# A change to a kernel

A Trainium2 kernel in raw Bass. Each change is traced through the code before it is run; then its result is given, and at the end why.

## The inputs

From the reference program:

~~~python
D_MODEL = 1024
BATCH = 1
SEQ = 256
DEPTH = 2
DEC_BATCH = 8
DEC_SEQ = 4
PAST_LEN = 256
PAGE_SIZE = 128
HEAD_DIM = 64
H_A = 8
H_B = 8
KV_B = 2
G_B = H_B // KV_B
H_IDX = 8
D_IDX = 64
MOBA_BLOCK = 256
MOBA_TOPK = 3
DSA_TOPK = 256
NUM_BUCKETS = 32
MAX_DISTANCE = 128
D_CONV = D_MODEL
CONV_W = 3
N_GROUPS = 4
EXPERTS_PER_GROUP = 8
N_EXPERTS = N_GROUPS * EXPERTS_PER_GROUP
EXPERT_TOPK = 2
D_EXPERT = D_MODEL // 2
EXPERT_ROWS = 128
MOBA_Q_CHUNK = 32
DSA_Q_CHUNK = 128
LN_EPS = 1e-5
N_ATTN_LAYERS = (DEPTH + 1) // 2
N_CONV_LAYERS = DEPTH // 2
ATTN_COLS = (H_A * HEAD_DIM, H_A * HEAD_DIM, H_A * HEAD_DIM,
             H_B * HEAD_DIM, KV_B * HEAD_DIM, KV_B * HEAD_DIM,
             H_IDX * D_IDX, D_IDX, H_IDX)
ATTN_SPLITS = tuple(int(s) for s in np.cumsum(ATTN_COLS)[:-1])
ATTN_IN = sum(ATTN_COLS)
ATTN_OUT = (H_A + H_B) * HEAD_DIM
kernel_name = 'hybrid_moba_dsa_shortconv_hmoe_step'
F32 = jnp.float32
~~~

The reference program's inputs, by name, type and shape:

~~~text
x_prompt: float32 [1, 256, 1024]
x_sample: float32 [8, 4, 1024]
cache_k_a: float32 [1, 20, 128, 8, 64]
cache_v_a: float32 [1, 20, 128, 8, 64]
cache_k_b: float32 [1, 20, 128, 2, 64]
cache_v_b: float32 [1, 20, 128, 2, 64]
cache_k_idx: float32 [1, 20, 128, 64]
state_conv: float32 [1, 8, 2, 1024]
page_table: int32 [8, 2]
rel_bias: float32 [32, 16]
w_attn_in: float32 [1, 1024, 2888]
w_attn_out: float32 [1, 1024, 1024]
w_conv_in: float32 [1, 1024, 3072]
conv_w: float32 [1, 3, 1024]
w_conv_out: float32 [1, 1024, 1024]
w_router_group: float32 [2, 1024, 4]
b_router_group: float32 [2, 4]
w_router_expert: float32 [2, 1024, 32]
b_router_expert: float32 [2, 32]
w_exp_gate: float32 [2, 32, 1024, 512]
w_exp_up: float32 [2, 32, 1024, 512]
w_exp_down: float32 [2, 32, 512, 1024]
ln_g: float32 [2, 2, 1024]
ln_b: float32 [2, 2, 1024]
~~~

## The kernel

This version passes the check below. Parts that the changes do not touch are left out, as marked.

~~~python
import math
from contextlib import ExitStack
import numpy as np
import concourse.bass as bass
from concourse import mybir
F32 = mybir.dt.float32
I32 = mybir.dt.int32
U32 = mybir.dt.uint32
ALU = mybir.AluOpType
ACT = mybir.ActivationFunctionType
AX = mybir.AxisListType
D = 1024
DC = D // 128
SEQ = 256
DEC_B, DEC_T = 8, 4
NS = DEC_B * DEC_T
NTOK = SEQ + NS
TILES = [(0, 128), (128, 128), (256, NS)]
STEPS = (0, 2, 1)
DEPTH = 2
ALPHA = (2 * DEPTH) ** 0.25
EPS = 1e-5
PAST, PAGE = 256, 128
N_PAGES = PAST // PAGE
NK_S = PAST + DEC_T
HD, HA, HB, KVB, HI = 64, 8, 8, 2, 8
HEADS = HA + HB
TOPK_P = 64
TOPK_S = 65
ROUNDS_P = TOPK_P // 8
ROUNDS_S = -(-TOPK_S // 8)
PADS_S = ROUNDS_S * 8 - TOPK_S
IDX_SCALE = 1.0 / math.sqrt(64 * HI)
QK_SCALE = 1.0 / math.sqrt(HD)
NEG, TAKEN = -1e30, -3e38
NE, NG, EPG, FE = 32, 4, 8, 512
FC = FE // 128
CAP = 64
PASSES = -(-NTOK // CAP)
SLOTS = PASSES * NE * CAP
DIST0 = PAST + DEC_T - 1
TABLE_W = 388
W_BLOCKS = [(2304, 512), (2816, 72), (0, 512), (512, 512), (1024, 512), (1536, 512), (2048, 256)]
QA, KA, QB, KB, QI, KI, KBS = 0, 4, 8, 12, 13, 17, 18
PROJ = ([(0, 128 * c, 128, QI + c, None, None) for c in range(4)]
# ... lines 46 to 51 left out
P_KI, P_IDX, P_VA, P_KB, P_END = 5, 8, 18, 24, 27
P_MOBA = 19
PROJ_END = [sum(1 for p in PROJ if p[0] <= k) for k in range(len(W_BLOCKS))]
C_ID, C_TRI, C_ONE, C_IOTA, C_STAY = 0, 128, 256, 384, 512
C_REP, C_PAT, C_HM, C_NEW, C_OH = 512, 768, 832, 840, 904
C_END = C_OH + TABLE_W
# ... lines 58 to 83 left out
def build(nc, t):
    with ExitStack() as ctx:
        build_in(nc, t, ctx)
def build_in(nc, t, ctx):
    def sem(name):
        return ctx.enter_context(nc.semaphore(name))
    TOTAL = 53200
    mem = ctx.enter_context(nc.sbuf_tensor("mem", [128, TOTAL], F32))
    def region(lo, hi):
        at = [lo]
        def take(*dims):
            n = int(np.prod(dims))
            a = mem[:, at[0]:at[0] + n]
            at[0] += n + n % 2
            assert at[0] <= hi, (lo, hi, at[0])
            names = "abcd"[:len(dims)]
            if len(dims) > 1:
                sizes = {x: d for x, d in zip(names[:-1], dims)}
                a = a.rearrange("p (" + " ".join(names) + ") -> p " + " ".join(names), **sizes)
            return a
        return take
    SLOT = 3 * DC * FE
    S0 = TOTAL - 3 * SLOT
    WORK = 9536
    common = region(0, WORK)
    CST = common(C_STAY)
    X = common(3, D)
    XT = common(DC, NTOK)
    LNP = common(2, D)
    WR = common(DEPTH, DC, NG + NE)
    RBI = common(DEPTH, NG + NE)
    SLOTI, SLOTQ, TOKI, IDXC, FLAG = common(6), common(6), common(2, 3, 2), common(2), common(2)
    TOKF, IDXG, IDXY, HITS = common(3, 2), common(NE // 2), common(NE // 2), common(NE // 2)
    ZERO = common(2 * SLOTS // 128)
    NEGH, L8, GT, GATE, EF, RK, QQ, SLOTF = common(1), common(8), common(6), common(6), common(6), common(6), common(6), common(6)
    TOP8, GIX, EIX, GSUM, RR, DEN = common(8), common(8), common(8), common(3), common(3), common(3)
    HOT, HOTK, LG, PEN, RANKT = common(3, NE), common(6, NE), common(NG + NE), common(NG), common(2, NE)
    STATS, MV, VE, RSTD = common(12), common(3, 2), common(3), common(3)
    XT_BANKS, LG_BANKS, RK_BANKS = (5, 6), (0, 4, 2), (7, 1, 3)
    ID, TRI, ONE = CST[:, C_ID:C_ID + 128], CST[:, C_TRI:C_TRI + 128], CST[:, C_ONE:C_ONE + 128]
    IOTA, IOTA_PAIR = CST[:, C_IOTA:C_IOTA + NE], CST[:, C_IOTA:C_IOTA + 2 * CAP]
    slots = [mem[:, S0 + k * SLOT:S0 + (k + 1) * SLOT] for k in range(3)]
    WG = [s[:, 0:4096].rearrange("p (c f) -> p c f", c=DC) for s in slots]
    WU = [s[:, 4096:8192].rearrange("p (c f) -> p c f", c=DC) for s in slots]
    WD = [s[:, 8192:12288].rearrange("p (c n) -> p c n", c=FC) for s in slots]
    slot0 = region(S0, S0 + SLOT)
    WOUT, V, KTOK = slot0(DC, D), slot0(3, 648), slot0(3, 704)
    att = region(S0 + SLOT, TOTAL)
    WIN = [att(DC, 512) for _ in range(3)]
    att_rest = region(S0 + 2 * SLOT, TOTAL)
    QKVT, BM = att_rest(19, NTOK), att_rest(17, 256)
    PB, COMB = att_rest(5, 256), att_rest(4, 256)
    YT = XT
    sample = region(S0 + SLOT, S0 + SLOT + 3 * 4096)
    KRAW = [sample(N_PAGES, 704) for _ in range(2)]
    KTB = [sample(6, NK_S) for _ in range(2)]
    over_bm = region(S0 + 2 * SLOT + 19 * NTOK, TOTAL)
    VRAW = [sample(N_PAGES, 640) for _ in range(2)] + [over_bm(N_PAGES, 640) for _ in range(4)] + [a[:, :, 0:640] for a in KRAW]
    KRAW.append(over_bm(N_PAGES, 704))
    OM = region(S0 + SLOT + 2 * N_PAGES * 704, S0 + 2 * SLOT)(2, 2, 512)
    QAS, QBS, QIS, PT = sample(4, DEC_B, 32), sample(DEC_B, 32), sample(DEC_B, 32), sample(4, 3, 128)
    RIS = [sample(NK_S) for _ in range(2)]
    work = region(WORK, S0)
    PTB, SELM, ACC, RELU = work(2, 2, 128), work(2, 256), work(2, 256), work(4, 256)
    YA = RELU
    SBIAS, SMASK, PS4, SCS = work(2, NK_S), work(NK_S), work(4, NK_S), work(NK_S + PADS_S)
    AC = work(C_END - C_STAY)
    TAB, RB = work(TABLE_W), work(17)
    MX, SUM, RIN = work(32), work(32), work(32)
    SMX, SSUM, SRIN, MX8, WVT, WV, WM, PGT, PN = work(4), work(4), work(4), work(8), work(8), work(2), work(2, 32), work(16), work(4, 32)
    REP, PAT, HM, NEW, OH = (AC[:, a - C_STAY:b - C_STAY] for a, b in (
        (C_REP, C_PAT), (C_PAT, C_HM), (C_HM, C_NEW), (C_NEW, C_OH), (C_OH, C_END)))
    NYP = 2
    moe = region(WORK, S0)
    HID, HT, YP, OHP = moe(2, FE), moe(2, FC, CAP), moe(NYP, D), moe(2, 3, 2 * CAP)
    XROW = moe(2, D)
    XG = XROW[:, 0, :]
    XT2 = XT.rearrange("p c n -> p (c n)")
    XGT = [a.rearrange("p (c n) -> p c n", c=DC) for a in (XT2[:, 0:DC * 2 * CAP], XT2[:, DC * 2 * CAP:2 * DC * 2 * CAP])]
    YG = region(WORK, S0)(6, D)
    WC = [slots[2 * (k // 3)][:, 4096 * (k % 3):4096 * (k % 3 + 1)].rearrange("p (c n) -> p c n", c=DC) for k in range(6)]
    WCO = region(S0 + SLOT, TOTAL)(DC, D)
    ULT = region(S0 + SLOT + 8192, TOTAL)(D)
    cv = region(WORK, S0)
    ZT, UB, HSB, CB = cv(DC, NTOK), cv(2, SEQ + 2 + DEC_B * 6), cv(2, NTOK), cv(2, NTOK)
    behind_yg = region(WORK + 6 * D, S0)
    SCT, UL = behind_yg(DC, 19), behind_yg(DC, 18)
    SCW = X[NS:NS + 19, 2, :]
    bank = [ctx.enter_context(nc.psum_tensor(f"bank{i}", [128, 512], F32)) for i in range(8)]
    SHIFTS = 16
    N_BIAS = 128 // SHIFTS + 9
    table_d = nc.dram_tensor("bias_table", [SHIFTS, 17, TABLE_W], F32).ap()
    ROW0, ROW1, NROWS, NOWHERE = 2 * NTOK + 1, 1, 3 * NTOK + 1, 4 * NTOK + 1
    xrows_d = [nc.dram_tensor(f"x_rows{i}", [NTOK, D], F32).ap() for i in range(DEPTH)]
    slot_tok_d = [nc.dram_tensor(f"slot_token{i}", [SLOTS, 2], I32).ap() for i in range(DEPTH)]
    yrows_d = [nc.dram_tensor(f"y_rows{i}", [NROWS, D], F32).ap() for i in range(DEPTH)]
    def token_rows(table, k, lo, n):
        if k == 0:
            return table[ROW0 + lo:ROW0 + lo + n]
        return table[ROW1:ROW1 + 2 * NTOK].rearrange("(t two) d -> t two d", two=2)[lo:lo + n, 0, :]
# ... lines 184 to 188 left out
    xT_psum, xT_evac, proj_psum, proj_evac = (sem(n) for n in ("xT_psum", "xT_evac", "proj_psum", "proj_evac"))
# ... lines 190 to 195 left out
    kt_psum, kt_evac, k_new, q_zero, q_cut, smp_S, smp_Sevac, smp_relu = (
        sem(n) for n in ("kt_psum", "kt_evac", "k_new", "q_zero", "q_cut", "smp_S", "smp_Sevac", "smp_relu"))
# ... lines 198 to 216 left out
    def linker(eng, own):
        n = [0]
        def link(ins):
            n[0] += 1
            ins.then_inc(own, 1)
            eng.wait_ge(own, n[0])
        return link
    def wait(eng, s, value):
        if isinstance(value, int) and value <= 0:
            return
        eng.wait_ge(s, value)
    def number(i, u):
        return 6 * i + u
    ORDER = [(2, 1, 0), (0, 2, 1)]
    def slot_of(layer, u):
        return ORDER[layer][u % 3]
    def slot_loads(layer, i, u):
        before = sum(1 for e in range(layer * NE) if slot_of(0, e) == slot_of(layer, u))
        return 16 * (before + 2 * i + u // 3 + 1)
    def store_count(layer, q):
        return 16 * (layer * (NPAIR // NYP) + q // NYP + 1)
    NPAIR = NE // 2
    def row_loads(layer, q):
        return 16 * (layer * (NPAIR // 2) + q // 2 + 1)
    AHEAD, NP, NSB = 4, 5, 2
    S_BANKS = (0, 1)
    def proj_bank(g):
        return 4 + g % 4 if g < P_MOBA else 6 + g % 2
# ... lines 245 to 249 left out
    def load_batch(eng, b, caches, buf, done):
        for pg in range(N_PAGES):
            page = eng.value_load(PGT[0:1, b * N_PAGES + pg:b * N_PAGES + pg + 1].bitcast(I32), min_val=0, max_val=n_phys - 1)
            for cache, lo, n in caches:
                eng.dma_start(buf[:, pg, lo:lo + n], cache[page]).then_inc(done, 16)
# ... lines 255 to 259 left out
    def _(sp):
# ... lines 261 to 264 left out
        for k, (lo, n) in enumerate(W_BLOCKS):
# ... lines 266 to 271 left out
        def load_ln(k):
            sp.dma_start(LNP[:, 0, :], t["ln_g"][k // 2, k % 2].partition_broadcast(128)).then_inc(ld_ln, 16)
            sp.dma_start(LNP[:, 1, :], t["ln_b"][k // 2, k % 2].partition_broadcast(128)).then_inc(ld_ln, 16)
        load_ln(0)
        sp.wait_ge(proj_evac, len(PROJ))
        sp.dma_start(t["new_v_a_prompt"].rearrange(flat).rearrange(tiled, p=128), V[:, 0:2, 0:512]).then_inc(st_rows, 16)
        sp.dma_start(t["new_v_b_prompt"].rearrange(flat).rearrange(tiled, p=128), V[:, 0:2, 512:640]).then_inc(st_rows, 16)
# ... lines 279 to 290 left out
        sp.dma_start(t["new_k_idx_sample"].rearrange("l b t d -> (l b t) d"), KTOK[0:NS, 2, 640:704]).then_inc(st_rows, 16)
        for b in range(2, DEC_B):
            wait(sp, kt_psum, 3 * (b - 2))
            if b == 2:
                sp.wait_ge(att_Oevac, HEADS // 2)
            load_batch(sp, b, k_caches, KRAW[b % 3], ld_k[b % 3])
        for b in range(6, DEC_B):
            sp.wait_ge(kt_psum, 3 * (b + 1))
            load_batch(sp, b, v_caches, VRAW[b], ld_v)
        sp.wait_ge(st_rows, 160)
        def load_gate_up(layer, e):
            i, u = e // 6, e % 6
            k = slot_of(layer, u)
            if e >= 3:
                sp.wait_ge(gu_psum, NE * layer + e - 2)
            sp.dma_start(WG[k], t["w_exp_gate"][layer, e].rearrange("(p c) f -> p c f", c=DC)).then_inc(ld_wg[k], 16)
            sp.dma_start(WU[k], t["w_exp_up"][layer, e].rearrange("(p c) f -> p c f", c=DC)).then_inc(ld_wu[k], 16)
        def load_down(layer, e):
            i, u = e // 6, e % 6
            k = slot_of(layer, u)
            if e >= 3:
                sp.wait_ge(dn_psum, NE * layer + e - 2)
            sp.dma_start(WD[k], t["w_exp_down"][layer, e].rearrange("(c p) n -> p c n", p=128)).then_inc(ld_wd[k], 16)
        def load_expert(layer, e):
            load_gate_up(layer, e)
            load_down(layer, e)
# ... lines 317 to 340 left out
        def load_outputs(layer):
            for k in range(NYP):
                sp.wait_ge(st_y[k], store_count(layer, NPAIR - NYP + k))
            for j in range(6):
                i = STEPS[j // 2]
                lo, n = TILES[i]
                sp.dma_start(YG[0:n, j, :], token_rows(yrows_d[layer], j % 2, lo, n)).then_inc(ld_y[j], 16)
# ... lines 348 to 354 left out
        def load_conv(half, parts=range(3)):
            for part in parts:
                lo = part * D + half * 512
                sp.dma_start(WC[3 * half + part], w_cv[:, :, lo:lo + 512]).then_inc(ld_wc[half], 16)
# ... lines 359 to 383 left out
        sp.wait_ge(st_out, 80)
    @block.gpsimd
    def _(pool):
        nc.gpsimd.memset(ZERO.bitcast(I32), NOWHERE).then_inc(zero_set, 1)
        nc.gpsimd.memset(NEGH, -0.5).then_inc(zero_set, 1)
        pool.wait_ge(zero_set, 2)
        nc.gpsimd.memset(TOKF, 1.0)
        for k, (row, step) in enumerate(((ROW0, 1), (ROW1, 2))):
            nc.gpsimd.iota(TOKI[:, k, :, 0].bitcast(I32), pattern=[[128, 3]], base=0, channel_multiplier=1)
            last = nc.gpsimd.iota(TOKI[:, k, :, 1].bitcast(I32), pattern=[[128 * step, 3]], base=row, channel_multiplier=step)
        last.then_inc(zero_set, 1)
        pool.wait_ge(zero_set, 3)
        nc.gpsimd.tensor_scalar(TOKF[:, :, 0], TOKI[:, 0, :, 0].bitcast(I32), float(-2 * NTOK), None, ALU.add).then_inc(zero_set, 1)
        def skew(offset, dims):
            return bass.AP(tensor=table_d.tensor, offset=offset, ap=dims)
        pitch = 17 * TABLE_W
        pool.wait_ge(ld_win[2], 16)
        pool.wait_ge(st_tab, 32)
        for a in range(128 // SHIFTS):
            rows = slice(SHIFTS * a, SHIFTS * (a + 1))
            pool.dma_start(BM[rows], skew(DIST0 - 128 - SHIFTS * a, [[pitch - 1, SHIFTS], [TABLE_W, 17], [1, 256]])).then_inc(ld_bias, 16)
        for q in range(4):
            for g in range(2):
                pool.dma_start(SBIAS[32 * q:32 * q + 32, g, :],
                               skew(DIST0 - PAST + 8 * g * TABLE_W, [[TABLE_W, 8], [pitch - 1, 4], [1, NK_S]])).then_inc(ld_bias, 16)
        pool.dma_start(SMASK[0:NS, :], skew(DIST0 - PAST + 16 * TABLE_W, [[0, 8], [pitch - 1, 4], [1, NK_S]])).then_inc(ld_bias, 16)
        for layer in range(DEPTH):
            pool.dma_start(slot_tok_d[layer].rearrange("(p n) o -> p (n o)", p=128), ZERO.bitcast(I32)).then_inc(st_zero, 16)
        for i in range(DEPTH):
            pool.dma_start(WR[:, i, :, 0:NG], t["w_router_group"][i].rearrange("(c p) n -> p c n", p=128)).then_inc(ld_small, 16)
            pool.dma_start(WR[:, i, :, NG:NG + NE], t["w_router_expert"][i].rearrange("(c p) n -> p c n", p=128)).then_inc(ld_small, 16)
            pool.dma_start(RBI[:, i, 0:NG], t["b_router_group"][i].partition_broadcast(128)).then_inc(ld_small, 16)
            pool.dma_start(RBI[:, i, NG:NG + NE], t["b_router_expert"][i].partition_broadcast(128)).then_inc(ld_small, 16)
        for u in range(2 * HB):
            h, qt = HA + u // 2, u % 2
            n = 128 * (qt + 1)
            if u == 0:
                pool.wait_ge(ld_bias, 16 * N_BIAS)
            pool.wait_ge(sel_ready, qt + 1)
            wait(pool, att_scored, 2 * HA + u - 3)
            nc.gpsimd.tensor_tensor(COMB[:, u % 4, 0:n], BM[:, h, 256 - n:256] if qt == 0 else BM[:, h, 0:n],
                                    SELM[:, qt, 0:n], ALU.add).then_inc(comb_ready, 1)
        pool.wait_ge(proj_evac, len(PROJ))
        for b in range(DEC_B):
            lo = SEQ + DEC_T * b
            wait(pool, smp_S, b - 1)
            nc.gpsimd.tensor_copy(KTB[b % 2][:, 0:4, PAST:NK_S], QKVT[:, KA:KA + 4, lo:lo + DEC_T])
            nc.gpsimd.tensor_copy(KTB[b % 2][:, 4, PAST:NK_S], QKVT[:, KB, lo:lo + DEC_T])
            nc.gpsimd.tensor_copy(KTB[b % 2][0:64, 5, PAST:NK_S], QKVT[0:64, KI, lo:lo + DEC_T]).then_inc(k_new, 1)
            if b == 1:
                pool.wait_ge(ld_pt, 16)
                pool.wait_ge(att_Oevac, HEADS // 2)
                for v in range(2, 6):
                    load_batch(pool, v, v_caches, VRAW[v], ld_v_pool)
        def rstd(k):
            for j, i in enumerate(STEPS):
                n = TILES[i][1]
                pool.wait_ge(ln_stat, 3 * k + j + 1)
                nc.gpsimd.tensor_tensor(RSTD[0:n, i:i + 1], VE[0:n, i:i + 1], NEGH[0:n], ALU.pow).then_inc(ln_rstd, 1)
        def experts(layer):
            base = NE * layer
            s = more[layer]
            pool.wait_ge(ln_done, 6 * layer + 3)
            nc.gpsimd.memset(XROW, 0.0).then_inc(zero_set, 1)
            pool.wait_ge(zero_set, 5 + layer)
            pool.wait_ge(st_x, 48 * (layer + 1))
            def gather(q):
                Q = NPAIR * layer + q
                pool.wait_ge(ix_ready, Q + 1)
                wait(pool, xg_T, Q - 1)
                pool.indirect_dma_start(
                    out=XROW[:, q % 2, :], out_offset=None, in_=xrows_d[layer],
                    in_offset=bass.IndirectOffsetOnAxis(ap=IDXG[:, q:q + 1].bitcast(I32), axis=0),
                    bounds_check=NTOK - 1, oob_is_err=False).then_inc(xr_ld[q % 2], 16)
            def scatter(q):
                pool.wait_ge(y_evac, base + 2 * q + 2)
                pool.indirect_dma_start(
                    out=yrows_d[layer], out_offset=bass.IndirectOffsetOnAxis(ap=IDXY[:, q:q + 1].bitcast(I32), axis=0),
                    in_=YP[:, q % NYP, :], in_offset=None,
                    bounds_check=NROWS - 1, oob_is_err=False).then_inc(st_y[q % NYP], 16)
            LAG = 3
# ... lines 465 to 473 left out
            with pool.If(full > 0):
# ... lines 475 to 480 left out
                with pool.Fori(1, PASSES) as r:
                    with pool.Fori(0, NE) as e:
# ... lines 483 to 486 left out
                        pool.indirect_dma_start(
                            out=XG[0:CAP, :], out_offset=None, in_=xrows_d[layer],
                            in_offset=bass.IndirectOffsetOnAxis(ap=IDXC[0:CAP, 0:1].bitcast(I32), axis=0),
                            bounds_check=NTOK - 1, oob_is_err=False).then_inc(s["gath"], 16)
                        pool.wait_ge(s["y"], n + 1)
                        pool.sem_inc(pool_passed, 1)
# ... lines 493 to 506 left out
    def _(act):
        def copy(out, in_):
            return nc.scalar.copy(out, in_)
        def silu(out, in_):
            return nc.scalar.activation(out, in_, ACT.Silu)
        act.wait_ge(rb_zero, 1)
        act.dma_start(RB[0:32, 0:16], t["rel_bias"]).then_inc(ld_rb, 16)
        act.dma_start(PGT[0:1, :].bitcast(I32), t["page_table"].rearrange("(o b) n -> o (b n)", o=1)).then_inc(ld_pt, 16)
        def evac_xT(k, steps=range(3)):
            for j in steps:
                lo, n = TILES[STEPS[j]]
                for half in range(2):
                    act.wait_ge(xT_psum, 6 * k + 2 * j + half + 1)
                    copy(XT[:, 4 * half:4 * half + 4, lo:lo + n],
                         bank[XT_BANKS[half]][:, :].rearrange("p (c n) -> p c n", c=4)[:, :, 0:n]).then_inc(xT_evac, 1)
        def route(layer):
            for j, i in enumerate(STEPS):
                lo, rows = TILES[i]
                act.wait_ge(ln_done, 6 * layer + j + 1)
                act.dma_start(xrows_d[layer][lo:lo + rows], X[0:rows, i, :]).then_inc(st_x, 16)
                evac_xT(2 * layer + 1, [j])
                m, n = 3 * layer + j, TILES[i][1]
                act.wait_ge(ro_top, 2 * m + 1)
                nc.scalar.activation(L8[0:n, 0:NG], L8[0:n, 0:NG], ACT.Exp, bias=GT[0:n, 0:1],
                                     accum_out=GSUM[0:n, i:i + 1]).then_inc(ro_exp, 1)
                act.wait_ge(ro_top, 2 * m + 2)
                nc.scalar.activation(RR[0:n, i:i + 1], TOP8[0:n, 1:2], ACT.Exp, bias=GT[0:n, 1:2]).then_inc(ro_exp, 1)
        evac_xT(0)
        def store_table():
            act.wait_ge(tab_psum, 1)
            copy(TAB[0:17, :], bank[7][0:17, 0:TABLE_W]).then_inc(tab_sb, 1)
            act.wait_ge(tab_sb, 1)
            for lo, n in ((0, 16), (16, 1)):
                act.dma_start(table_d[:, lo:lo + n, :].rearrange("p h n -> h p n"),
                              TAB[lo:lo + n, :].unsqueeze(1).to_broadcast([n, SHIFTS, TABLE_W])).then_inc(st_tab, 16)
        def evac_proj(g):
            _, _, n, chunk, tile, col = PROJ[g]
            act.wait_ge(proj_psum, g + 1)
            src = bank[proj_bank(g)]
            if (tile, n) == (2, 512):
                for r in range(4):
                    last = copy(V[0:NS, 2, n // 4 * r:n // 4 * (r + 1)], src[NS * r:NS * r + NS, 0:n // 4])
                last.then_inc(proj_evac, 1)
            elif chunk is None:
                rows = TILES[tile][1]
                copy(V[0:rows, tile, col:col + n], src[0:rows, 0:n]).then_inc(proj_evac, 1)
            elif chunk == KB:
                copy(QKVT[:, KB, :], src[:, 0:NTOK])
                copy(QKVT[0:64, KBS, :], src[64:128, 0:NTOK])
                copy(QKVT[64:128, KBS, :], src[0:64, 0:NTOK]).then_inc(proj_evac, 1)
            elif chunk == KI:
                copy(QKVT[0:64, KI, :], src[0:64, 0:NTOK])
                copy(QKVT[64:128, KI, :], src[0:64, 0:NTOK]).then_inc(proj_evac, 1)
            else:
                copy(QKVT[:, chunk, :], src[:, 0:NTOK]).then_inc(proj_evac, 1)
        def relu_idx(i):
            n = 128 * (i // HI + 1)
            act.wait_ge(idx_psum, i + 1)
            wait(act, idx_acc, i - 3)
            nc.scalar.activation(RELU[:, i % 4, 0:n], bank[i % 4][:, 0:n], ACT.Relu).then_inc(idx_relu, 1)
        def exps(u):
            n = 128 * (u % 2 + 1)
            act.wait_ge(att_scored, u + 1)
            nc.scalar.activation(PB[:, u % NP, 0:n], PB[:, u % NP, 0:n], ACT.Exp, bias=MX[:, u:u + 1], scale=-1.0,
                                 accum_out=SUM[:, u:u + 1]).then_inc(att_exp, 1)
        def evac_T(u):
            act.wait_ge(att_T, u + 1)
            wait(act, att_O, u - 1)
            copy(PTB[:, u % 2, 0:u % 2 + 1, :], bank[2 + u % 2][:, 0:128 * (u % 2 + 1)].rearrange("p (a b) -> p a b", b=128)).then_inc(att_Tevac, 1)
        def unit(u):
            evac_T(u)
            if u + AHEAD < 2 * HEADS:
                exps(u + AHEAD)
            if u % 4 == 3:
                act.wait_ge(att_O, u + 1)
                y = YA[:, u // 4, :] if u < 2 * HA else YT[:, u // 4, 0:SEQ]
                copy(y, bank[4 + (u // 4) % 2][:, 0:SEQ]).then_inc(att_Oevac, 1)
        for g in range(P_MOBA):
            evac_proj(g)
# ... lines 586 to 621 left out
        for mixer in range(2):
            act.wait_ge(smp_yT, mixer + 1)
            copy(YT[:, 4 * mixer:4 * mixer + 4, SEQ:NTOK],
                 bank[4 + mixer][:, 0:4 * NS].rearrange("p (c n) -> p c n", c=4)).then_inc(smp_y, 1)
        def experts(layer):
            base = NE * layer
            def gathered(i, v):
                Q = base // 2 + 3 * i + v
                v = (3 * i + v) % 2
                act.wait_ge(xg_T, Q + 1)
                wait(act, gu_psum, 2 * Q - 2)
                for half in range(2):
                    last = copy(XGT[v][:, 4 * half:4 * half + 4, :],
                                bank[half][:, 0:8 * CAP].rearrange("p (c n) -> p c n", c=4))
                last.then_inc(xg_evac, 1)
            def output(i, u):
                e = number(i, u)
                E, k, q = base + e, u % 2, e // 2
                act.wait_ge(dn_psum, E + 1)
                wait(act, st_y[q % NYP], store_count(layer, q) - 16)
                for half in range(2):
                    last = copy(YP[CAP * k:CAP * k + CAP, q % NYP, 512 * half:512 * half + 512],
                                bank[6 + k][CAP * half:CAP * half + CAP, :])
                last.then_inc(y_evac, 1)
            def step(i, u, before, nxt):
                E, k = base + number(i, u), u % 2
                act.wait_ge(gu_psum, E + 1)
                wait(act, ht_T, E - 1)
                silu(HID[CAP:2 * CAP, k, :], bank[2 + k][0:CAP, :]).then_inc(silu_done, 1)
                if nxt is not None:
                    gathered(*nxt)
                if before is not None:
                    output(*before)
# ... lines 655 to 688 left out
        for j in range(DC):
            k = j % 2
            act.wait_ge(cv_psum, 3 * j + 1)
            wait(act, cv_u, j - 1)
            copy(HSB[:, k, :], bank[3 * k][:, 0:NTOK]).then_inc(cv_h, 1)
        act.wait_ge(cv_lT, 1)
        copy(ULT[0:18, 0:512], bank[6][0:18, :])
# ... lines 696 to 699 left out
    def _(dve):
        link = linker(dve, dve_own)
        V_ = nc.vector
# ... lines 703 to 705 left out
        def evac_ktok(g):
            dve.wait_ge(ktok_psum, g + 1)
            i, part = g // 2, g % 2
            n = TILES[i][1]
            lo, cols = (0, 512) if part == 0 else (512, 192)
            V_.tensor_copy(KTOK[0:n, i, lo:lo + cols], bank[6 + g % 2][0:n, 0:cols]).then_inc(ktok_evac, 1)
# ... lines 712 to 722 left out
        def select_top(scores, rounds, rows):
            for _ in range(rounds):
                link(V_.max(MX8[0:rows, :], scores))
                link(V_.match_replace(scores, MX8[0:rows, :], scores, TAKEN))
        def select_prompt(r):
            qt = r // ROUNDS_P
            n = 128 * (qt + 1)
            acc = ACC[:, qt, 0:n]
            if r % ROUNDS_P == 0:
                link(V_.scalar_tensor_tensor(acc, acc, IDX_SCALE, BM[:, 16, 128:256] if qt == 0 else BM[:, 16, :], ALU.mult, ALU.add))
            select_top(acc, 1, 128)
            if r % ROUNDS_P == ROUNDS_P - 1:
                V_.tensor_scalar(SELM[:, qt, 0:n], acc, TAKEN / 2, NEG, ALU.is_ge, ALU.mult).then_inc(sel_ready, 1)
        def score(u):
            h, qt = u // 2, u % 2
            n = 128 * (qt + 1)
            dve.wait_ge(att_S, u + 1)
            wait(dve, att_T, u - NP + 1)
            if h < HA:
                bias = BM[:, h, 128:256] if qt == 0 else BM[:, h, :]
            else:
                dve.wait_ge(comb_ready, u - 2 * HA + 1)
                bias = COMB[:, u % 4, 0:n]
            V_.tensor_tensor_reduce(PB[:, u % NP, 0:n], bank[S_BANKS[u % NSB]][:, 0:n], bias, -QK_SCALE, 3e38,
                                    ALU.add, ALU.min, MX[:, u:u + 1]).then_inc(att_scored, 1)
        def norm(u):
            n = 128 * (u % 2 + 1)
            dve.wait_ge(att_exp, u + 1)
            link(V_.reciprocal(RIN[:, u:u + 1], SUM[:, u:u + 1]))
            V_.tensor_scalar(PB[:, u % NP, 0:n], PB[:, u % NP, 0:n], RIN[:, u:u + 1], None, ALU.mult).then_inc(att_p, 1)
        for r in range(2 * ROUNDS_P):
            select_prompt(r)
        for u in range(AHEAD):
            score(u)
        for u in range(2 * HEADS):
            norm(u)
            if u + AHEAD < 2 * HEADS:
                score(u + AHEAD)
            if u % 2 == 1 and u > 2 * HA and (u - 2 * HA) // 2 < 6:
                evac_ktok((u - 2 * HA) // 2)
        V_.memset(QAS, 0.0)
        V_.memset(QBS, 0.0).then_inc(q_zero, 1)
        dve.wait_ge(q_zero, 1)
        for h in range(HA):
            p, c = 64 * (h % 2), h // 2
            kv = 64 * (h // (HB // KVB))
            def cut(lo, chunk):
                return QKVT[lo:lo + 64, chunk, SEQ:NTOK].rearrange("p (b q) -> p b q", b=DEC_B)
            V_.tensor_copy(QAS[p:p + 64, c, :, 4 * h:4 * h + 4], cut(p, QA + c))
            V_.tensor_copy(QBS[kv:kv + 64, :, 4 * h:4 * h + 4], cut(p, QB + c))
            last = V_.tensor_copy(QIS[0:64, :, 4 * h:4 * h + 4], cut(p, QI + c))
        last.then_inc(q_cut, 1)
        dve.wait_ge(w_psum, 1)
        for g in range(2):
            link(V_.tensor_tensor(WVT, bank[7][:, 8 * g:8 * g + 8], HM, ALU.mult))
            link(V_.tensor_reduce(WV[:, g:g + 1], WVT, AX.X, ALU.add))
            V_.tensor_scalar(WM[:, g, :], PAT[:, 32 * g:32 * g + 32], WV[:, g:g + 1], None, ALU.mult).then_inc(w_mat, 1)
        for g in range(2):
            dve.wait_ge(smp_S, 4 * g + 4)
            link(V_.tensor_tensor_reduce(PS4[:, g, :], bank[4][:, 0:NK_S], SBIAS[:, 0, :], QK_SCALE, -3e38,
                                         ALU.add, ALU.max, SMX[:, g:g + 1]))
            V_.tensor_scalar(SMX[:, g:g + 1], SMX[:, g:g + 1], -1.0, None, ALU.mult).then_inc(smp_scored, 1)
            V_.tensor_tensor(PS4[:, 2 + g, :], bank[5][:, 0:NK_S], SBIAS[:, 1, :], ALU.add).then_inc(smp_Sevac, 1)
        def norm_sample(j):
            g = j % 2
            dve.wait_ge(smp_exp, j + 1)
            link(V_.reciprocal(SRIN[:, j:j + 1], SSUM[:, j:j + 1]))
            link(V_.tensor_scalar(PS4[:, j, :], PS4[:, j, :], SRIN[:, j:j + 1], None, ALU.mult))
            V_.tensor_tensor(PN[:, j, :].rearrange("p (b q) -> p b q", b=DEC_B),
                             PS4[:, j, PAST:NK_S].unsqueeze(1).to_broadcast([128, DEC_B, DEC_T]),
                             NEW[:, 32 * g:32 * g + 32].rearrange("p (b q) -> p b q", b=DEC_B), ALU.mult).then_inc(smp_p, 1)
        norm_sample(0)
        norm_sample(1)
# ... lines 796 to 801 left out
        for g in range(2):
            dve.wait_ge(smp_O, g + 1)
            V_.tensor_tensor(OM[:, 0, g, :].rearrange("p (h d) -> p h d", h=HA),
                             bank[4 + g][:, :].rearrange("p (h d) -> p h d", h=HA), mask, ALU.mult).then_inc(smp_cut, 1)
        dve.wait_ge(smp_Sevac, 2)
        for g in range(2):
# ... lines 808 to 813 left out
        for g in range(2):
            dve.wait_ge(smp_O, 2 + g + 1)
            for kv in range(KVB):
                heads = slice(HB // KVB * kv, HB // KVB * (kv + 1))
                last = V_.tensor_tensor(OM[:, 1, g, :].rearrange("p (h d) -> p h d", h=HB)[:, heads, :],
                                        bank[6 + g][:, HD * kv:HD * kv + HD].unsqueeze(1).to_broadcast([128, HB // KVB, HD]),
                                        mask[:, heads, :], ALU.mult)
            last.then_inc(smp_cut, 1)
        def norm_rows(k, j):
            i = STEPS[j]
            n = TILES[i][1]
            x = X[0:n, i, :]
            V_.bn_stats(STATS[0:n, 0:6], X[0:n, i, 0:512])
            link(V_.bn_stats(STATS[0:n, 6:12], X[0:n, i, 512:D]))
            link(V_.bn_aggr(MV[0:n, i, :], STATS[0:n, :]))
            V_.tensor_scalar(VE[0:n, i:i + 1], MV[0:n, i, 1:2], EPS, None, ALU.add).then_inc(ln_stat, 1)
            dve.wait_ge(ld_ln, 32 * (k + 1))
            link(V_.scalar_tensor_tensor(x, x, MV[0:n, i, 0:1], LNP[0:n, 0, :], ALU.subtract, ALU.mult))
            dve.wait_ge(ln_rstd, 3 * k + j + 1)
            V_.scalar_tensor_tensor(x, x, RSTD[0:n, i:i + 1], LNP[0:n, 1, :], ALU.mult, ALU.add).then_inc(ln_done, 1)
        def mixed(layer, j):
            i = STEPS[j]
            n = TILES[i][1]
            dve.wait_ge(op_psum, 3 * layer + j + 1)
            parts = ([bank[2 * i + half][:, :] for half in range(2)] if n == 128
                     else [bank[4][NS * r:NS * r + NS, 0:D // 4] for r in range(4)])
            for r, y in enumerate(parts):
                w = D // len(parts)
                x = X[0:n, i, w * r:w * r + w]
                last = V_.scalar_tensor_tensor(x, x, ALPHA, y, ALU.mult, ALU.add)
            link(last)
            norm_rows(2 * layer, j)
# ... lines 846 to 869 left out
        def rank(layer, j):
            i = STEPS[j]
            n = TILES[i][1]
            dve.wait_ge(ro_rank, 3 * layer + j + 1)
            link(V_.tensor_tensor(RANKT[0:n], bank[RK_BANKS[j]][0:n, 0:NE].unsqueeze(1).to_broadcast([n, 2, NE]),
                                  HOTK[0:n, 2 * i:2 * i + 2, :], ALU.mult))
            link(V_.tensor_reduce(RK[0:n, 2 * i:2 * i + 2], RANKT[0:n], AX.X, ALU.add))
        def choose_rows(layer, i, v):
            q = 3 * i + v
            Q = NE // 2 * layer + q
# ... lines 880 to 893 left out
        def find_rows(layer, q):
            Q = NPAIR * layer + q
            dve.wait_ge(ix_psum, Q + 1)
            found = bank[q % 2]
            link(V_.tensor_scalar(HITS[:, q:q + 1], found[:, 1:2], -0.5, 1.5, ALU.mult, ALU.add))
            V_.tensor_scalar(IDXG[:, q:q + 1].bitcast(I32), found[:, 0:1], HITS[:, q:q + 1], float(2 * NTOK), ALU.mult, ALU.add)
            V_.tensor_scalar(IDXY[:, q:q + 1].bitcast(I32), found[:, 0:1], float(NOWHERE), None, ALU.add).then_inc(ix_ready, 1)
        def route(layer):
# ... lines 902 to 936 left out
            def hidden(i, u, q):
                E, k = base + number(i, u), u % 2
                dve.wait_ge(silu_done, E + 1)
                h = HID[CAP:2 * CAP, k, :]
                V_.tensor_tensor(h, h, bank[2 + k][CAP:2 * CAP, :], ALU.mult).then_inc(h_done, 1)
                if q is not None:
                    find_rows(layer, q)
                dve.wait_ge(ht_T, E + 1)
                wait(dve, dn_psum, E - 1)
                V_.tensor_copy(HT[:, k, :, :], bank[4 + k][:, 0:FC * CAP].rearrange("p (f n) -> p f n", f=FC)).then_inc(ht_evac, 1)
# ... lines 947 to 979 left out
        for j in range(DC):
# ... lines 981 to 988 left out
            V_.tensor_tensor(us[:, :, 2:6], HSB[:, k, SEQ:NTOK].rearrange("p (b q) -> p b q", b=DEC_B),
                             gate_c[:, SEQ:NTOK].rearrange("p (b q) -> p b q", b=DEC_B), ALU.mult).then_inc(cv_u, 1)
            dve.wait_ge(cv_u, j + 1)
            w = [SCT[:, j, 16 + i:17 + i] for i in range(3)]
# ... lines 993 to 996 left out
            for i in (1, 2):
                link(V_.scalar_tensor_tensor(cp, up[:, i:i + SEQ], w[i], cp, ALU.mult, ALU.add))
                link(V_.scalar_tensor_tensor(cs, us[:, :, i:i + 4], w[i], cs, ALU.mult, ALU.add))
            V_.tensor_tensor(ZT[:, j, :], CB[:, k, :], bank[3 * k + 1][:, 0:NTOK], ALU.mult).then_inc(cv_z, 1)
        route(1)
        experts(1)
    @block.tensor
    def _(pe):
        mm = nc.tensor.matmul
        def tr(out, in_, n):
            return nc.tensor.transpose(out, in_, ID[0:n, 0:n] if n is not None else ID[CAP:2 * CAP, CAP:2 * CAP])
        def bias_table():
            pe.wait_ge(ld_rb, 32)
            mm(bank[7][0:17, 0:TABLE_W], RB[0:33, :], OH[0:33, :], start=True, stop=True).then_inc(tab_psum, 1)
        def transpose_x(k, steps=range(3)):
            for j in steps:
                i = STEPS[j]
                n = TILES[i][1]
                for half in range(2):
                    m = 6 * k + 2 * j + half
                    wait(pe, xT_evac, m - 1)
                    for c in range(4):
                        last = tr(bank[XT_BANKS[half]][:, 128 * c:128 * c + n], X[0:n, i, 128 * (4 * half + c):128 * (4 * half + c + 1)], n)
                    last.then_inc(xT_psum, 1)
# ... lines 1021 to 1024 left out
        def project_in(g):
            load, lo, n, chunk, tile, _ = PROJ[g]
            if g == 0 or PROJ[g - 1][0] != load:
                pe.wait_ge(ld_win[load % 3], 16 * (load // 3 + 1))
            wait(pe, proj_evac, g - 3 if g < P_MOBA else g - 1)
            w = WIN[load % 3][:, :, lo:lo + n]
            out = bank[proj_bank(g)]
            for c in range(DC):
                if (tile, n) == (2, 512):
                    for r in range(4):
                        last = mm(out[NS * r:NS * r + NS, 0:n // 4], XT[:, c, SEQ:NTOK], w[:, c, n // 4 * r:n // 4 * (r + 1)],
                                  start=c == 0, stop=c == DC - 1)
                elif chunk is None:
                    tok, rows = TILES[tile]
                    last = mm(out[0:rows, 0:n], XT[:, c, tok:tok + rows], w[:, c, :], start=c == 0, stop=c == DC - 1)
                else:
                    last = mm(out[0:n, 0:NTOK], w[:, c, :], XT[:, c, :], start=c == 0, stop=c == DC - 1)
            last.then_inc(proj_psum, 1)
        def keys_to_tokens(g):
            (lo, n), part = TILES[g // 2], g % 2
            wait(pe, ktok_evac, g - 1)
            out = bank[6 + g % 2]
            if part == 0:
                for c in range(4):
                    last = tr(out[0:n, 128 * c:128 * c + 128], QKVT[:, KA + c, lo:lo + n], 128)
            else:
                tr(out[0:n, 0:128], QKVT[:, KB, lo:lo + n], 128)
                last = tr(out[0:n, 128:192], QKVT[0:64, KI, lo:lo + n], 64)
            last.then_inc(ktok_psum, 1)
        def index_scores(i):
            qt, h = i // HI, i % HI
            p, n = 64 * (h % 2), 128 * (qt + 1)
            wait(pe, idx_relu, i - 3)
            mm(bank[i % 4][:, 0:n], QKVT[p:p + 64, QI + h // 2, 128 * qt:128 * qt + 128], QKVT[p:p + 64, KI, 0:n],
               start=True, stop=True).then_inc(idx_psum, 1)
        def scores(u):
            h, qt = u // 2, u % 2
            n, p = 128 * (qt + 1), 64 * (h % 2)
            if h < HA:
                q, k = QA + h // 2, KA + h // 2
            else:
                b = h - HA
                q, k = QB + b // 2, KB if b % 2 == b // (HB // KVB) else KBS
            wait(pe, att_scored, u - NSB + 1)
            mm(bank[S_BANKS[u % NSB]][:, 0:n], QKVT[p:p + 64, q, 128 * qt:128 * qt + 128], QKVT[p:p + 64, k, 0:n],
               start=True, stop=True).then_inc(att_S, 1)
        def transpose_p(u):
            pe.wait_ge(att_p, u + 1)
            wait(pe, att_Tevac, u - 1)
            for kt in range(u % 2 + 1):
                last = tr(bank[2 + u % 2][:, 128 * kt:128 * kt + 128], PB[:, u % NP, 128 * kt:128 * kt + 128], 128)
            last.then_inc(att_T, 1)
        def values(u):
            h, qt = u // 2, u % 2
            pe.wait_ge(att_Tevac, u + 1)
            if u % 4 == 0:
                wait(pe, att_Oevac, u // 4 - 1)
            col = 64 * h if h < HA else 512 + 64 * ((h - HA) // (HB // KVB))
            out = bank[4 + (h // 2) % 2][64 * (h % 2):64 * (h % 2) + 64, 128 * qt:128 * qt + 128]
            for kt in range(qt + 1):
                last = mm(out, V[:, kt, col:col + 64], PTB[:, u % 2, kt, :], start=kt == 0, stop=kt == qt)
            last.then_inc(att_O, 1)
        def unit(u):
            if u + AHEAD == 2 * HA:
                pe.wait_ge(proj_evac, P_KB)
            if u + AHEAD < 2 * HEADS:
                scores(u + AHEAD)
            transpose_p(u)
            if u >= 1:
                if u - 1 == 2 * HA:
                    pe.wait_ge(proj_evac, P_END)
                values(u - 1)
        for g in range(P_MOBA):
# ... lines 1098 to 1102 left out
            if g == P_IDX:
                pe.wait_ge(proj_evac, P_KI)
            if P_IDX <= g < P_IDX + HI:
                index_scores(2 * (g - P_IDX))
                index_scores(2 * (g - P_IDX) + 1)
        pe.wait_ge(idx_relu, 2 * HI)
        pe.wait_ge(proj_evac, P_VA - 2)
        for u in range(AHEAD):
            scores(u)
        for k in range(P_END - P_MOBA):
            project_in(P_MOBA + k)
            if k == 0:
                pe.wait_ge(proj_evac, P_VA)
            unit(2 * k)
            unit(2 * k + 1)
        pe.wait_ge(proj_evac, P_END)
        for u in range(2 * HA, 2 * HEADS):
            unit(u)
            if u % 2 == 1 and (u - 2 * HA) // 2 < 6:
                keys_to_tokens((u - 2 * HA) // 2)
        values(2 * HEADS - 1)
        def project_small(feat, w):
            lo = TILES[2][0]
            for c in range(DC):
                for r in range(4):
                    last = mm(bank[4][NS * r:NS * r + NS, 0:D // 4], feat[:, c, lo:lo + NS],
                              w[:, c, D // 4 * r:D // 4 * (r + 1)], start=c == 0, stop=c == DC - 1)
            last.then_inc(op_psum, 1)
        def project(i, half, feat, w, chunks=range(DC)):
            lo, n = TILES[i]
            for c in chunks:
                rows = YA[:, c, lo:lo + n] if feat is YT and c < 4 and lo < SEQ else feat[:, c, lo:lo + n]
                last = mm(bank[2 * i + half][0:n, :], rows, w[:, c, 512 * half:512 * half + 512],
                          start=c == 0, stop=c == DC - 1)
            if half == 1 and chunks[-1] == DC - 1:
                last.then_inc(op_psum, 1)
        pe.wait_ge(att_Oevac, HEADS // 2)
        for g in range(2):
            last = mm(bank[7][:, 8 * g:8 * g + 8], REP[0:NS, 128 * g:128 * g + 128], V[0:NS, 2, 640:648], start=True, stop=True)
        last.then_inc(w_psum, 1)
        pe.wait_ge(q_cut, 1)
        def transpose_keys(b):
            pe.wait_ge(ld_k[b % 3], 16 * 3 * N_PAGES * (b // 3 + 1))
            for j in range(3):
                g = 3 * b + j
                wait(pe, kt_evac, g - 3)
                if j < 2:
                    for c in range(4):
                        last = tr(bank[g % 4][:, 128 * c:128 * c + 128], KRAW[b % 3][:, j, 128 * c:128 * c + 128], 128)
                else:
                    for pg in range(N_PAGES):
                        tr(bank[g % 4][:, 128 * pg:128 * pg + 128], KRAW[b % 3][:, pg, 512:640], 128)
                        last = tr(bank[g % 4][0:64, 256 + 128 * pg:384 + 128 * pg], KRAW[b % 3][:, pg, 640:704], 128)
                last.then_inc(kt_psum, 1)
        transpose_keys(0)
        for b in range(DEC_B):
            if b + 1 < DEC_B:
                transpose_keys(b + 1)
            pe.wait_ge(kt_evac, 3 * b + 3)
            pe.wait_ge(k_new, b + 1)
            if b == 4:
                pe.wait_ge(smp_Sevac, 1)
                pe.wait_ge(smp_relu, 1)
            rows = slice(32 * (b % 4), 32 * (b % 4) + 32)
            for c in range(4):
                mm(bank[4][rows, 0:NK_S], QAS[:, c, b, :], KTB[b % 2][:, c, :], start=c == 0, stop=c == 3)
            mm(bank[5][rows, 0:NK_S], QBS[:, b, :], KTB[b % 2][:, 4, :], start=True, stop=True)
            mm(bank[6][rows, 0:NK_S], QIS[0:64, b, :], KTB[b % 2][0:64, 5, :], start=True, stop=True).then_inc(smp_S, 1)
        pe.wait_ge(smp_relu, 2)
        pe.wait_ge(w_mat, 2)
# ... lines 1173 to 1175 left out
        def transpose_sample(j):
            pe.wait_ge(smp_p, j + 1)
            for kt in range(2):
                tr(bank[2 + j % 2][:, 128 * kt:128 * kt + 128], PS4[:, j, 128 * kt:128 * kt + 128], 128)
            tr(bank[2 + j % 2][0:NS, 256:384], PN[:, j, :], 128).then_inc(smp_T, 1)
        def values_sample(mixer, g, lo, n):
            for kt in range(3):
                for r in range(4):
                    rows = slice(32 * r, 32 * r + 32)
                    v = VRAW[4 * g + r][:, kt, lo:lo + n] if kt < 2 else V[0:NS, 2, lo:lo + n]
                    p = PT[:, 2 * mixer + g, kt, rows] if kt < 2 else PT[0:NS, 2 * mixer + g, 2, rows]
                    last = mm(bank[4 + 2 * mixer + g][rows, 0:n], p, v, start=kt == 0, stop=kt == 2)
            last.then_inc(smp_O, 1)
        def to_tokens(mixer):
            pe.wait_ge(smp_cut, 2 * mixer + 2)
            for c in range(4):
                for g in range(2):
                    last = mm(bank[4 + mixer][:, NS * c:NS * c + NS], OM[:, mixer, g, 128 * c:128 * c + 128],
                              PAT[:, 32 * g:32 * g + 32], start=g == 0, stop=g == 1)
            last.then_inc(smp_yT, 1)
# ... lines 1196 to 1217 left out
        def logits(layer, j):
            k, (lo, n) = 2 * layer + 1, TILES[STEPS[j]]
            pe.wait_ge(ln_done, 6 * layer + j + 1)
            transpose_x(k, [j])
            pe.wait_ge(xT_evac, 6 * k + 2 * j + 2)
            for c in range(DC):
                last = mm(bank[LG_BANKS[j]][0:n, 0:NG + NE], XT[:, c, lo:lo + n], WR[:, layer, c, :], start=c == 0, stop=c == DC - 1)
            last.then_inc(ro_psum, 1)
        def ranks(layer, j):
            pe.wait_ge(ro_hot, 3 * layer + j + 1)
            out, (_, n) = bank[RK_BANKS[j]], TILES[STEPS[j]]
            for q in range(j):
                rows = TILES[STEPS[q]][1]
                mm(out[0:n, 0:NE], ONE[0:rows, 0:n], HOT[0:rows, STEPS[q], :], start=q == 0, stop=False)
            last = mm(out[0:n, 0:NE], TRI[0:n, 0:n], HOT[0:n, STEPS[j], :], start=j == 0, stop=True)
            if j == 2:
                for q in range(3):
                    rows = TILES[STEPS[q]][1]
                    last = mm(out[0:1, NE:2 * NE], ONE[0:rows, 0:1], HOT[0:rows, STEPS[q], :], start=q == 0, stop=q == 2)
            last.then_inc(ro_rank, 1)
# ... lines 1238 to 1253 left out
        def experts(layer):
            base = NE * layer
            def chunk(x, c):
                return x.rearrange("n (p c) -> n p c", c=DC)[:, :, c]
            def gate_up(x, wg, wu, out, up_ready=None):
                for c in range(DC):
                    mm(out[0:CAP, :], x[:, c, :], wg[:, c, :], start=c == 0, stop=c == DC - 1)
                    if c == 0 and up_ready is not None:
                        pe.wait_ge(*up_ready)
                    last = mm(out[CAP:2 * CAP, :], x[:, c, :], wu[:, c, :], start=c == 0, stop=c == DC - 1)
                return last
            def transpose_h(h, out):
                for f in range(FC):
                    last = tr(out[:, CAP * f:CAP * f + CAP], h[:, 128 * f:128 * f + 128], None)
                return last
            def down(h, wd, out):
                for f in range(FC):
                    for half in range(2):
                        last = mm(out[CAP * half:CAP * half + CAP, :], h[:, f, :], wd[:, f, 512 * half:512 * half + 512],
                                  start=f == 0, stop=f == FC - 1)
                return last
            def find_rows(q):
                Q = NPAIR * layer + q
                pe.wait_ge(oh_ready, Q + 1)
                for j, (_, n) in enumerate(TILES):
                    last = mm(bank[q % 2][:, 0:2], OHP[0:n, q % 2, j, :], TOKF[0:n, j, :], start=j == 0, stop=j == 2)
                last.then_inc(ix_psum, 1)
            def gathered(q):
                Q = NPAIR * layer + q
                pe.wait_ge(xr_ld[q % 2], row_loads(layer, q))
                wait(pe, xg_evac, Q)
                pe.wait_ge(ix_ready, min(Q + 2, NPAIR * (layer + 1)))
                for c in range(DC):
                    last = tr(bank[c // 4][:, 2 * CAP * (c % 4):2 * CAP * (c % 4 + 1)], chunk(XROW[:, q % 2, :], c), 2 * CAP)
                last.then_inc(xg_T, 1)
            def output(i, u):
                E, k, s = base + number(i, u), u % 2, slot_of(layer, u)
                pe.wait_ge(ht_evac, E + 1)
                wait(pe, y_evac, E - 1)
                pe.wait_ge(ld_wd[s], slot_loads(layer, i, u))
                down(HT[:, k, :, :], WD[s], bank[6 + k]).then_inc(dn_psum, 1)
# ... lines 1295 to 1376 left out
_INS = ["x_prompt", "x_sample", "cache_k_a", "cache_v_a", "cache_k_b", "cache_v_b", "cache_k_idx", "state_conv", "page_table",
        "rel_bias", "w_attn_in", "w_attn_out", "w_conv_in", "conv_w", "w_conv_out", "w_router_group", "b_router_group",
        "w_router_expert", "b_router_expert", "w_exp_gate", "w_exp_up", "w_exp_down", "ln_g", "ln_b"]
_OUTS = [("y_prompt", (1, SEQ, D)), ("y_sample", (DEC_B, DEC_T, D)),
# ... lines 1381 to 1386 left out
def kernel(**inputs):
# ... lines 1388 to 1394 left out
    for name, a in arrays.items():
        t[name] = nc.dram_tensor(name, a.shape, mybir.dt.from_np(a.dtype), kind="ExternalInput").ap()
    for name, shape in _OUTS:
        t[name] = nc.dram_tensor(name, shape, F32, kind="ExternalOutput").ap()
# ... lines 1399 to 1402 left out
~~~

## The check

Each version is built for the chip and then run in the instruction-level simulator with its race detector on. The run must end, and the outputs must be finite and agree with the reference within bounds. A version can fail by a data race, a semaphore race, a deadlock, NaN or inf, wrong values, a read of memory that it has not written, or a refusal by the build. The simulator fills memory that was never written with NaN and refuses most reads of bytes that still belong to an earlier tile.

## Change 1, to the kernel above

~~~diff
--- before.py
+++ after.py
@@ -414,6 +414,9 @@
             pool.dma_start(WR[:, i, :, NG:NG + NE], t["w_router_expert"][i].rearrange("(c p) n -> p c n", p=128)).then_inc(ld_small, 16)
             pool.dma_start(RBI[:, i, 0:NG], t["b_router_group"][i].partition_broadcast(128)).then_inc(ld_small, 16)
             pool.dma_start(RBI[:, i, NG:NG + NE], t["b_router_expert"][i].partition_broadcast(128)).then_inc(ld_small, 16)
+        pool.wait_ge(proj_evac, P_VA)
+        nc.gpsimd.memset(QAS, 0.0)
+        nc.gpsimd.memset(QBS, 0.0).then_inc(q_zero, 1)
         for u in range(2 * HB):
             h, qt = HA + u // 2, u % 2
             n = 128 * (qt + 1)
@@ -750,6 +753,17 @@
             dve.wait_ge(att_exp, u + 1)
             link(V_.reciprocal(RIN[:, u:u + 1], SUM[:, u:u + 1]))
             V_.tensor_scalar(PB[:, u % NP, 0:n], PB[:, u % NP, 0:n], RIN[:, u:u + 1], None, ALU.mult).then_inc(att_p, 1)
+        def cut_query(h):
+            if h == 0:
+                dve.wait_ge(q_zero, 1)
+                dve.wait_ge(proj_evac, P_KB)
+            p, c = 64 * (h % 2), h // 2
+            kv = 64 * (h // (HB // KVB))
+            def cut(lo, chunk):
+                return QKVT[lo:lo + 64, chunk, SEQ:NTOK].rearrange("p (b q) -> p b q", b=DEC_B)
+            V_.tensor_copy(QAS[p:p + 64, c, :, 4 * h:4 * h + 4], cut(p, QA + c))
+            V_.tensor_copy(QBS[kv:kv + 64, :, 4 * h:4 * h + 4], cut(p, QB + c))
+            V_.tensor_copy(QIS[0:64, :, 4 * h:4 * h + 4], cut(p, QI + c)).then_inc(q_cut, 1)
         for r in range(2 * ROUNDS_P):
             select_prompt(r)
         for u in range(AHEAD):
@@ -758,20 +772,10 @@
             norm(u)
             if u + AHEAD < 2 * HEADS:
                 score(u + AHEAD)
+            if HA <= u < 2 * HA:
+                cut_query(u - HA)
             if u % 2 == 1 and u > 2 * HA and (u - 2 * HA) // 2 < 6:
                 evac_ktok((u - 2 * HA) // 2)
-        V_.memset(QAS, 0.0)
-        V_.memset(QBS, 0.0).then_inc(q_zero, 1)
-        dve.wait_ge(q_zero, 1)
-        for h in range(HA):
-            p, c = 64 * (h % 2), h // 2
-            kv = 64 * (h // (HB // KVB))
-            def cut(lo, chunk):
-                return QKVT[lo:lo + 64, chunk, SEQ:NTOK].rearrange("p (b q) -> p b q", b=DEC_B)
-            V_.tensor_copy(QAS[p:p + 64, c, :, 4 * h:4 * h + 4], cut(p, QA + c))
-            V_.tensor_copy(QBS[kv:kv + 64, :, 4 * h:4 * h + 4], cut(p, QB + c))
-            last = V_.tensor_copy(QIS[0:64, :, 4 * h:4 * h + 4], cut(p, QI + c))
-        last.then_inc(q_cut, 1)
         dve.wait_ge(w_psum, 1)
         for g in range(2):
             link(V_.tensor_tensor(WVT, bank[7][:, 8 * g:8 * g + 8], HM, ALU.mult))
@@ -1140,7 +1144,7 @@
         for g in range(2):
             last = mm(bank[7][:, 8 * g:8 * g + 8], REP[0:NS, 128 * g:128 * g + 128], V[0:NS, 2, 640:648], start=True, stop=True)
         last.then_inc(w_psum, 1)
-        pe.wait_ge(q_cut, 1)
+        pe.wait_ge(q_cut, HA)
         def transpose_keys(b):
             pe.wait_ge(ld_k[b % 3], 16 * 3 * N_PAGES * (b // 3 + 1))
             for j in range(3):
~~~

### Trace

1. The diff, hunk by hunk.
 - Hunk 1, gpsimd: after the `ld_small` loads and before the `COMB` loop, adds `pool.wait_ge(proj_evac, P_VA)`, a memset of QAS and a memset of QBS with `.then_inc(q_zero, 1)`.
 - Hunk 2, vector: adds `cut_query(h)`, which for h = 0 waits on `q_zero` 1 and `proj_evac` P_KB. It copies QKVT sample columns to QAS, QBS and QIS and increments `q_cut` each time.
 - Hunk 3, vector: calls `cut_query(u - HA)` for u = 8..15 and removes the old memsets, wait, loop and single `q_cut` increment after the unit loop.
 - Hunk 4, tensor: `wait_ge(q_cut, 1)` becomes `wait_ge(q_cut, HA)`, which is 8.

2. Counts. `q_zero` still gets one increment and one wait at 1. `q_cut` gets 8 increments, one for each h = 0..7, and the PE waits for 8, which only the full set reaches. `q_zero` sits on the second memset only. The Trainium skill's GPSIMD page says core k starts instruction N+1 after its own share of N, and that completion needs all eight cores. So completion of the QBS memset implies that every core has passed its QAS share. The counts close.

3. Where QAS and QBS lie. SLOT = 3·8·512 = 12288 and S0 = 53200 − 36864 = 16336. `sample = region(S0 + SLOT, ...)` starts at 28624. Offsets from that base, in fp32 words per partition:
 - two KRAW of 1408: 0..2816;
 - two KTB of 6·260 = 1560: 2816..5936;
 - two VRAW of 1280: 5936..8496;
 - QAS, 4·8·32 = 1024: 8496..9520;
 - QBS, 256: 9520..9776;
 - QIS, 256: 9776..10032.

4. What else uses those words. `att = region(S0 + SLOT, TOTAL)` has the same base, and `WIN = [att(DC, 512) for _ in range(3)]` gives blocks of 4096: WIN[0] 0..4096, WIN[1] 4096..8192, WIN[2] 8192..12288. QAS, QBS and QIS therefore all lie in WIN[2]. QAS and QBS cover its words 304..1584, which is contraction chunk c = 0 from column 304, chunks 1 and 2 whole, and chunk 3 up to column 48. WIN[2] is the input weight buffer of every load with `load % 3 == 2`.

5. Which loads use WIN[2], and until when? W_BLOCKS has seven entries, k = 0..6, so k = 2, `(0, 512)`, and k = 5, `(1536, 512)`, go there. By ATTN_COLS, columns 1536..2047 are the QB queries. Most of the PROJ list is left out, but the constants fit one layout. Block 0 is g 0..3, block 1 is up to g 7 (P_IDX = 8), QA is g 8..11, KA is g 12..15, and VA begins at g 16. This agrees with `pe.wait_ge(proj_evac, P_VA - 2)`, that is 16, before the first scores. P_VA = 18 is then the two prompt value tiles, and g 18 is the sample tile, giving P_MOBA = 19.
 QB is therefore g 19..22, KB is g 23 (P_KB = 24), and the last three VB tiles end at P_END = 27. Independently of that layout, the printed `pe.wait_ge(proj_evac, P_KB)` before `scores(16)` marks QB and KB as complete only at 24.

6. Is the gpsimd memset ordered behind the last use of WIN[2]? Its new guard is `proj_evac >= 18`, meaning that g 0..17 are evacuated. Projections g 19..22 come later: the PE issues `project_in(P_MOBA + k)` for k = 0..7 inside the unit loop. Trip k = 0 issues g 19, a middle trip k = 3 issues g 22, and the last trip k = 7 issues g 26. Each QB group executes `w = WIN[load % 3][:, :, lo:lo + n]` with load 5, reading all eight chunks of its 128 columns.
 At `proj_evac` 18 none of these four has been evacuated. The count guarantees the completion of g 17 only.

7. Does another earlier wait on the Pool close the gap? Before the memset the Pool executes `pool.wait_ge(ld_win[2], 16)`, the first load of WIN[2] (block 2), and `pool.wait_ge(st_tab, 32)`. The following DMA starts do not wait for the projections. `ld_win[2]` 32, the arrival of block 5, is waited on by the PE for g 19 and not by the Pool. `pool.wait_ge(ld_bias, ...)` and `sel_ready` stand after the memsets. So neither the block 5 DMA write nor the reads for g 19..22 are ordered with the memset.
 The body of the SP load loop is partly left out. WIN[2] can be reloaded only after g 11, and its PE readers g 19..22 are printed as coming after P_VA, so no form of that load can make the PE reads precede `proj_evac` 18.

8. Consequence. The Pool writes WIN[2] words 304..1584 while the SP queue's DMA may be writing them and the PE may be reading them. If the memset falls between, QB projections use zeroed weights. If it falls before the DMA lands, the DMA puts weights into QAS and QBS in place of zeros, and the untouched entries of the block-diagonal queries become weights. Both would be wrong values, but the unordered pair itself is met first, because the race detector watches it.

9. The version before the change for comparison: the vector memset followed `norm` and `evac_ktok` of the late units. `evac_ktok` waits on `ktok_psum`, which the PE issues after `pe.wait_ge(proj_evac, P_END)`. That removed position supplied the order, and the new wait at 18 does not replace it.

10. Remaining places. `cut_query` waits for `proj_evac` 24, so its reads of QA, QB and QI chunks (all up to g 22) and its writes into WIN[2] follow g 19..22. The later h = 1..7 come after that wait on the same engine, so those writes are closed. The partition starts 0 and 64 are those of the removed loop.
 Could the vector wait at u = 8 hang? The PE issues g 23 at k = 4, before `unit(8)`, and needs `proj_evac` 22 for it. The ACT order of `evac_proj(23)` against `unit(9)` lies in left-out lines, so it cannot be settled. It is reached only after the block 5 reads anyway. The Pool's wait at 18 precedes COMB, which first matters at u = 16, and g 17 is projected before the PE reaches any unit, so no cycle shows there.

11. Weighing. The only firm fault is the memset of QAS and QBS against WIN[2] under a guard six projections too early. It exists on every schedule because no chain orders the Pool after g 19..22. A hang depends on unseen lines, and the values are a consequence of the race. The expected outcome is a reported data race between the gpsimd memset and the weight load or the PE reads.

Verdict before the run: it fails with a data race (chance of passing: 4 in 100).

### Result

The version failed with a data race.

~~~text
RaceCondition: Single-core race (core 0)
WRITE(mem) without proper synchronization with prior op WRITE(mem) that updates ld_win2 to 32, but this WRITE only waited on ld_win2 >= 16. The prior op is SDMA packets on HWDGE queue of SP (qSPDynamicHW) engines 0,1,2,3,4,5,6,7,8,9,10,11,12,13,14,15 (#9 on engine 0).
Prior Instruction I-64 :  SP DMACopy wait:S[proj_psum]>=12 out=[dt.float32@mem_set+36816:[[53200, 128], [512, 8], [1, 512]]] in=[dt.float32@w_attn_in_set+1536:[[2888, 128], [369664, 8], [1, 512]]] queue=qSPDynamicHW mode=Copy oob_is_err=True cce_op=AluOpType.bypass single_packet=False ant_dge_precooked=True  update:S[ld_win2]+=16
Current Instruction I-1121 :  PL Memset wait:S[proj_evac]>=18 out=[dt.float32@mem_set+37120:[[53200, 128], [1, 1024]]] mode=Const constant=0 
~~~

## Trying a fix

Step 7 found this pair. I-64 is block 5's load into WIN[2] at 36816, raising ld_win2 to 32; I-1121 zeroes QAS at 37120 after proj_evac 18. The Pool needs P_KB; cut_query moves behind score(16), whose PE scores already need P_KB, removing step 10's hang doubt.

~~~diff
--- before.py
+++ after.py
@@ -415,5 +415,5 @@
             pool.dma_start(RBI[:, i, 0:NG], t["b_router_group"][i].partition_broadcast(128)).then_inc(ld_small, 16)
             pool.dma_start(RBI[:, i, NG:NG + NE], t["b_router_expert"][i].partition_broadcast(128)).then_inc(ld_small, 16)
-        pool.wait_ge(proj_evac, P_VA)
+        pool.wait_ge(proj_evac, P_KB)
         nc.gpsimd.memset(QAS, 0.0)
         nc.gpsimd.memset(QBS, 0.0).then_inc(q_zero, 1)
@@ -773,6 +773,6 @@
             if u + AHEAD < 2 * HEADS:
                 score(u + AHEAD)
-            if HA <= u < 2 * HA:
-                cut_query(u - HA)
+            if 2 * HA - AHEAD <= u < 3 * HA - AHEAD:
+                cut_query(u - 2 * HA + AHEAD)
             if u % 2 == 1 and u > 2 * HA and (u - 2 * HA) // 2 < 6:
                 evac_ktok((u - 2 * HA) // 2)
~~~

Evacuation 24 follows block 5's arrival, which the PE awaits, and projections 19 to 22, so both memsets follow every use of WIN[2]. The Pool now delays COMB, but score(16) cannot start before proj_evac 24 anyway. Cuts at u = 12 to 19 still give q_cut 8 increments, and their waits follow score(16), so no cycle appears. A reader or wait in a left-out line remains the main risk. Chance of passing: 91 in 100.

The patched version passed the check.

The run confirms the patch, which was not run on a chip: the load and the matmuls that read WIN[2] now precede the memsets. It cures the fault. It gives up an earlier start of the memsets and of the COMB adds behind them, and four units of the cuts' head start.

The shift of `cut_query` was not tested alone, so it is not shown to be needed. Memsets on the vector engine, just before the patched `cut_query(0)`, would be another place, which no run tried. The try's "The Pool needs P_KB" asks for one count more than the overlay does: by the layout of step 5, `proj_evac` 23 already covers g 22. That layout, and so the try's "projections 19 to 22", rests on the PROJ list, most of which is left out.

## Why change 1 failed

The rule comes from the code: QAS and QBS lie inside WIN[2], so zeroing them must come after the buffer's final load has landed and been used.

A chip could be harmed: g 19 is also released at `proj_evac` 18, so the memset could zero weights that g 19..22 still read. Before change 1 the vector memsets stood after the unit loop, behind the PE's wait on P_END.

The trace in hindsight. The forecast was right, and steps 4 to 7 decided it.

Step 11 is off by one in "a guard six projections too early": by the layout of step 5 the last WIN[2] reader is g 22, covered at `proj_evac` 23, five counts past 18. Six is the distance to P_KB.

Step 7's "only after g 11" rested on left-out lines; the wait in the message bears it out. The run does not decide the hang that step 10 left open: the patched version moves `cut_query` to u = 12..19.

To carry over. When a write is moved earlier into memory that overlays a rotating buffer, compute which buffer it overlaps, then check that its waits order it after the last load into those words before their new use and after that load's last reader, not merely after an earlier load of the same buffer.
